# A change to a kernel

A Trainium2 kernel in Tile. Each change is traced through the code before it is run; then its result is given, and at the end why.

## The inputs

From the reference program:

~~~python
D_MODEL = 1024
BATCH = 1
SEQ = 512
DEPTH = 2
N_A_LAYERS = DEPTH // 2
N_B_LAYERS = DEPTH - N_A_LAYERS
MEM_LEN = 256
MEM_HEADS = 4
MEM_HEAD_DIM = 64
MEM_W = MEM_HEADS * MEM_HEAD_DIM
MIX_W = D_MODEL
MAIN_W = MIX_W - MEM_W
GLA_HEADS = 4
GLA_DV = MAIN_W // GLA_HEADS
GLA_DK = GLA_DV // 2
GLA_RANK = 16
GLA_GATE_NORM = 16.0
GLA_CHUNK = 16
NSA_HEADS = 12
NSA_GROUPS = 4
NSA_HEAD_DIM = MAIN_W // NSA_HEADS
NSA_REP = NSA_HEADS // NSA_GROUPS
CMP_BLOCK = 32
CMP_STRIDE = 16
CMP_HIDDEN = 128
SEL_BLOCK = 64
SEL_TOPK = 16
WINDOW = 512
Q_BLOCK = 64
REL_BUCKETS = 32
REL_MAX_DIST = 128
FFN_DIM = 2816
CONV_WIDTH = 3
EPS = 1e-6
GLA_SIZES = (GLA_HEADS * GLA_DK, GLA_HEADS * GLA_DK, GLA_HEADS * GLA_DV, GLA_HEADS * GLA_DV, GLA_RANK, MEM_W)
GLA_IN = sum(GLA_SIZES)
NSA_SIZES = (NSA_HEADS * NSA_HEAD_DIM, NSA_HEADS * 3, MEM_W)
NSA_IN = sum(NSA_SIZES)
SHARED_KV_W = 6 * NSA_GROUPS * NSA_HEAD_DIM
kernel_name = 'hybrid_gla_nsa_yoco_trunk'
~~~

The reference program's inputs, by name, type and shape:

~~~text
x: float32 [1, 512, 1024]
mem: float32 [1, 256, 1024]
norm_mix: float32 [2, 1024]
norm_mem: float32 [2, 1024]
w_mem_kv: float32 [2, 1024, 512]
w_out: float32 [2, 1024, 1024]
norm_ffn: float32 [2, 1024]
w_up: float32 [2, 1024, 5632]
conv_w: float32 [2, 3, 5632]
conv_b: float32 [2, 5632]
w_down: float32 [2, 2816, 1024]
gla_w_in: float32 [1, 1024, 2576]
gla_w_gate_up: float32 [1, 16, 384]
gla_b_gate: float32 [1, 384]
gla_out_norm: float32 [1, 192]
nsa_w_in: float32 [1, 1024, 1060]
kv_norm: float32 [1024]
w_kv_shared: float32 [1024, 1536]
cmp_pos: float32 [2, 32, 64]
cmp_w1: float32 [2, 2048, 128]
cmp_b1: float32 [2, 128]
cmp_w2: float32 [2, 128, 64]
cmp_b2: float32 [2, 64]
rel_bias: float32 [32, 12]
final_norm: float32 [1024]
~~~

## The kernel

This version passes the check below. Parts that the changes do not touch are left out, as marked.

~~~python
import math
from contextlib import ExitStack
import numpy as np
import concourse.bacc as bacc
import concourse.bass as bass
import concourse.tile as tile
from concourse import mybir
from concourse.bass_utils import run_bass_kernel_spmd
from concourse.masks import make_identity
F32 = mybir.dt.float32
FR = mybir.dt.float32r
AF = mybir.ActivationFunctionType
ALU = mybir.AluOpType
AX = mybir.AxisListType
S = 512
D = 1024
KC = 8
MEM = 256
FFN = 2816
NJ = FFN // 128
EPS = 1e-6
BIG = 1e30
GLA_H, DK, DV = 4, 96, 192
V_GAIN = 0
V_TAP = 64
V_CMPB1 = V_TAP + 2 * 44 * 4
V_POS = V_CMPB1 + 2
V_CMPB2 = V_POS + 32
V_GON = V_CMPB2 + 1
V_N = V_GON + 6
def _blocks(w, cols, width=128):
    a = w[:, cols]
    if a.shape[1] < width:
        a = np.concatenate([a, np.zeros((a.shape[0], width - a.shape[1]), a.dtype)], axis=1)
    return a.reshape(-1, 128, width).transpose(1, 0, 2).reshape(128, -1)
# ... lines 36 to 38 left out
    def add(name, a):
        index.setdefault(name, []).append(len(chunks))
        chunks.append(a)
    def moving(name, w, cols, rows):
        a = _blocks(w, cols, len(cols))
        a = a.reshape(128, 8, len(cols))
        for k in range(0, 8, rows):
            add(name, a[:, k:k + rows].reshape(128, -1))
# ... lines 47 to 86 left out
def pack_vectors(i):
# ... lines 88 to 97 left out
    cols.append(np.tile(i["gla_out_norm"][0], 4).reshape(6, 128).T)
# ... lines 99 to 114 left out
    def bucket(d):
        d = np.maximum(d, 0)
        large = 16 + (np.log(np.maximum(d, 1) / 16.0) / math.log(8.0) * 16).astype(np.int64)
        return np.where(d < 16, d, np.minimum(large, 31))
    def onehot(d):
        oh = np.zeros((33, d.size), np.float32)
        oh[np.where(d < 0, 32, bucket(d)), np.arange(d.size)] = 1.0
        return oh
# ... lines 123 to 126 left out
def host_inputs(i):
    wp, index = pack_weights(i)
    gw, nw = i["gla_w_in"][0], i["nsa_w_in"][0]
    arrays = {
# ... lines 131 to 135 left out
        "wgl": np.ascontiguousarray(_blocks(nw, np.arange(768, 804), 36)),
        "gup": np.concatenate([i["gla_w_gate_up"][0], i["gla_w_gate_up"][0], i["gla_b_gate"]]),
        "cw2": np.concatenate([i["cmp_w2"][0], i["cmp_w2"][0], i["cmp_w2"][1]], axis=1),
        "cb2": np.ascontiguousarray(i["cmp_b2"][1:2]),
        "rel": np.ascontiguousarray(i["rel_bias"]),
    }
    arrays.update(shape_constants())
    return arrays, index
class Trunk:
    def __init__(self, nc, tc, ctx, I, out, W):
        self.nc, self.tc, self.I, self.out, self.W = nc, tc, I, out, W
        P = lambda name, bufs, **kw: ctx.enter_context(tc.tile_pool(name=name, bufs=bufs, **kw))
        self.const = P("const", 1)
        self.keep = P("keep", 1)
        self.xp = P("xp", 8)
        self.wraw = P("wraw", 3)
        self.wsp = P("wsp", 3)
        self.tmp = P("tmp", 1)
        self.small = P("small", 4)
        self.psum = P("psum", 1, space=bass.MemoryType.PSUM)
        self.dram = P("dram", 1, space=bass.MemoryType.DRAM)
        self.n = 0
    def t(self, pool, shape, tag, dt=F32, bufs=None):
        self.n += 1
        kw = {} if bufs is None else {"bufs": bufs}
        name = f"{tag}_{self.n}"
        n = math.prod(shape[1:])
        if pool in (self.psum, self.dram, self.small) or n % 64 == 0:
            return pool.tile(shape, dt, tag=tag, name=name, **kw)
        flat = pool.tile([shape[0], (n + 63) // 64 * 64], dt, tag=tag, name=name, **kw)[:, :n]
        dims = "abcd"[:len(shape) - 1]
        return flat.rearrange(f"p ({' '.join(dims)}) -> p {' '.join(dims)}", **dict(zip(dims, shape[1:])))
    def ps(self, tag):
        return self.t(self.psum, [128, 512], tag, bufs={"acc": 2, "sc": 2, "pt": 2, "po": 2}[tag])
    def setup(self):
        nc, I = self.nc, self.I
        self.wlr = self.const.tile([128, 152], F32, tag="wlr", name="wlr")[:, 24:]
        nc.sync.dma_start(self.wlr, I["wlr"])
        self.vec = self.t(self.const, [128, V_N], "vec")
        nc.scalar.dma_start(self.vec, I["vec"])
        self.h = [self.t(self.keep, [128, S], f"h{k}") for k in range(KC)]
        for k in range(KC):
            (nc.scalar if k % 2 else nc.sync).dma_start(self.h[k], I["xT"][128 * k:128 * k + 128, :])
        self.ident = self.t(self.const, [128, 128], "ident")
        make_identity(nc, self.ident)
        self.ones = self.t(self.const, [128, 128], "ones")
        nc.vector.memset(self.ones, 1.0)
        idle = self.ps("pt")
        for _ in range(14):
            nc.tensor.matmul(idle[:, :128], self.ones, self.ones, start=True, stop=True)
        self.mhalf = self.t(self.const, [128, 8], "mhalf")
        nc.scalar.activation(self.mhalf, self.ones[:, :8], AF.Copy, scale=-0.5)
    def gain(self, n, k):
        return self.vec[:, V_GAIN + 8 * n + k:V_GAIN + 8 * n + k + 1]
    def wload(self, i):
        raw = self.t(self.wraw, [128, 1024], "wraw")
        self.nc.sync.dma_start(raw, self.I["wp"][i])
        return raw
    def wget(self, i, gain=None, ks=range(KC)):
        nc = self.nc
        raw = self.wload(i)
        if gain is not None:
            a, n = V_GAIN + 8 * gain + ks[0], len(ks)
            g = self.vec[:, a:a + n].unsqueeze(2).to_broadcast([128, n, 1024 // n])
            v = raw.rearrange("p (k c) -> p k c", k=n)
            nc.gpsimd.tensor_tensor(out=v, in0=v, in1=g, op=ALU.mult)
        wh = self.t(self.wsp, [128, 1024], "wh", FR)
        wl = self.t(self.wsp, [128, 1024], "wl", FR)
        nc.scalar.activation(wh, raw, AF.Copy)
        nc.vector.tensor_tensor(out=wl, in0=raw, in1=wh.bitcast(F32), op=ALU.subtract)
        return wh, wl
    def split(self, src, pool, shape, tag, scale=None):
        hi = self.t(pool, shape, tag + "h", FR)
        lo = self.t(pool, shape, tag + "l", FR)
        self.split_to(hi, lo, src, scale)
        return hi, lo
    def split_to(self, hi, lo, src, scale=None):
        nc = self.nc
        if scale is None:
            nc.scalar.activation(hi, src, AF.Copy)
            nc.vector.tensor_tensor(out=lo, in0=src, in1=hi.bitcast(F32), op=ALU.subtract)
        else:
            nc.scalar.activation(hi, src, AF.Copy, scale=scale)
            nc.vector.scalar_tensor_tensor(out=lo, in0=src, scalar=scale, in1=hi.bitcast(F32), op0=ALU.mult, op1=ALU.subtract)
    def split_x(self, gain, ks=range(KC)):
        for k in ks:
            self.x[k] = self.split(self.h[k], self.xp, [128, S], "x", scale=None if gain is None else self.gain(gain, k))
    def projA(self, ps, w, M=128, N=S, x=None, late=False, at=()):
        wh, wl = w
        x = x or self.x
        steps = [(k, u, i) for k in range(KC) for u, i in ((wh, 0), (wl, 0), (wh, 1))]
        if late:
            steps.sort(key=lambda t: t[1] is wl)
        at = dict(at)
        for n, (k, u, i) in enumerate(steps):
            if n in at:
                at[n]()
            self.nc.tensor.matmul(ps[:M, :N], u[:, M * k:M * k + M], x[k][i][:, :N], start=n == 0, stop=n == 23)
    def projB(self, *a, **kw):
        for _ in self.stepsB(*a, **kw):
            pass
    def stepsB(self, name, first, rows, N, banks, x, gain=None):
        nc = self.nc
        for c in range(KC // rows):
            ks = range(rows * c, rows * c + rows)
            wh, wl = self.wget(self.W[name][first + c], gain, ks)
            for r, k in enumerate(ks):
                xh, xl = x[k]
                a, b = wh[:, N * r:N * r + N], wl[:, N * r:N * r + N]
                for t, ps in enumerate(banks):
                    ts = slice(128 * t, 128 * t + 128)
                    for n, (s_, m_) in enumerate(((xh[:, ts], a), (xh[:, ts], b), (xl[:, ts], a))):
                        nc.tensor.matmul(ps[:, :N], s_, m_, start=k == 0 and n == 0, stop=k == KC - 1 and n == 2)
                    yield
    def sq_step(self, k, src, N, tag=""):
        nc = self.nc
        if k == 0:
            self.sqacc = self.t(self.tmp if not tag else self.mpool, [128, N], "sqacc" + tag, bufs=1)
            nc.scalar.activation(self.sqacc, src, AF.Square)
        else:
            sq = self.t(self.tmp if not tag else self.mpool, [128, N], "sq" + tag, bufs=2)
            nc.scalar.activation(sq, src, AF.Square)
            nc.vector.tensor_tensor(out=self.sqacc, in0=self.sqacc, in1=sq, op=ALU.add)
    def rms_sums(self, N, tag):
        nc, nt = self.nc, N // 128
        ps = self.ps("pt")
        for t in range(nt):
            nc.tensor.matmul(ps[:, t:t + 1], self.sqacc[:, 128 * t:128 * t + 128], self.ones[:, 0:1], start=True, stop=True)
        self.rc = self.t(self.small, [128, nt], "rc" + tag, bufs=2)
        nc.vector.tensor_scalar(self.rc, ps[:, :nt], 1.0 / D, EPS, op0=ALU.mult, op1=ALU.add)
        nc.gpsimd.tensor_tensor(out=self.rc, in0=self.rc, in1=self.mhalf[:, :nt], op=ALU.pow)
    def rms_rows(self, N, tag):
        pb = self.ps("pt")
        for t in range(N // 128):
            self.nc.tensor.transpose(pb[:, 128 * t:128 * t + 128], self.rc[:, t:t + 1].to_broadcast([128, 128]), self.ident)
        self.rb = self.t(self.tmp if not tag else self.mpool, [128, N], "rb" + tag, bufs=1)
        self.nc.scalar.copy(self.rb, pb[:, :N])
    def rms_at(self, first, second, N=S, tag=""):
        return {first: lambda: self.rms_sums(N, tag), second: lambda: self.rms_rows(N, tag)}
    def residual(self, m, ps, gain, split=True):
        nc = self.nc
        nc.vector.tensor_tensor(out=self.h[m], in0=ps, in1=self.h[m], op=ALU.add)
        self.sq_step(m, self.h[m], S)
        if split:
            self.split_x(gain, [m])
    def dup(self, dst, src, lo):
        for r in range(2):
            self.nc.sync.dma_start(dst[64 * r:64 * r + 64], src[lo:lo + 64])
    def stack_k(self, dst, kd):
        nc = self.nc
        nc.scalar.activation(dst, kd, AF.Copy)
        nc.vector.tensor_tensor(out=dst[64:], in0=kd[64:], in1=dst[64:].bitcast(F32), op=ALU.subtract)
    def stack_q(self, qf, pool, qpool, bufs=1):
        out = []
        for hh in range(2):
            qd = self.t(qpool, [128, S], "qd", bufs=2)
            self.dup(qd, qf, 64 * hh)
            out.append([self.t(pool, [128, S], f"Q{c}{hh}", FR, bufs=bufs) for c in "hl"])
            self.split_to(out[hh][0], out[hh][1], qd)
        return out
    def project_q(self, w, rb, pool, bufs=1):
        ps = self.ps("acc")
        self.projA(ps, w)
        qf = self.t(pool, [128, S], "qf", bufs=bufs)
        self.nc.vector.scalar_tensor_tensor(out=qf, in0=ps, scalar=-0.125, in1=rb, op0=ALU.mult, op1=ALU.mult)
        return qf
    def mem_kv(self, l, keep):
        nc, I = self.nc, self.I
        mK = []
        with self.tc.tile_pool(name=f"memp{l}", bufs=2, side="right") as pool:
            mx = []
            self.mpool = pool
            for k in range(KC):
                mt = self.t(pool, [128, MEM], "mt", bufs=3)
                nc.sync.dma_start(mt, I["memT"][128 * k:128 * k + 128, :])
                self.sq_step(k, mt, MEM, "m")
                mh = self.t(pool, [128, MEM], f"mh{k}", FR, bufs=1)
                ml = self.t(pool, [128, MEM], f"ml{k}", FR, bufs=1)
                self.split_to(mh, ml, mt, self.gain(2 + l, k))
                mx.append((mh, ml))
            pk = [self.ps("acc") for _ in range(2)]
            self.projA(pk[0], self.wget(self.W[f"memk{l}"][0]), N=MEM, x=mx, at={12: lambda: self.rms_sums(MEM, "m")})
            self.projA(pk[1], self.wget(self.W[f"memk{l}"][1]), N=MEM, x=mx, at={8: lambda: self.rms_rows(MEM, "m")})
            rc, rb = self.rc, self.rb
            for m in range(2):
                ps = pk[m]
                kf = self.t(pool, [128, MEM], "mkf", bufs=1)
                nc.vector.tensor_tensor(out=kf, in0=ps[:, :MEM], in1=rb, op=ALU.mult)
                for hh in range(2):
                    kd = self.t(pool, [128, MEM], "mkd")
                    self.dup(kd, kf, 64 * hh)
                    K = self.t(keep, [128, MEM], f"mK{2 * m + hh}", FR, bufs=1)
# ... lines 328 to 335 left out
    def mem_att(self, qfs, pool, mK, mV, mo, first, fill, qpool):
        nc = self.nc
        Q, P, PT = {}, {}, {}
# ... lines 339 to 354 left out
        def turn(m, qt):
            ts = slice(128 * qt, 128 * qt + 128)
            if qt == 0:
                PT[m] = [self.t(pool, [128, 2, S], f"mPT{hh}", bufs=1) for hh in range(2)]
            for hh in range(2):
                pt = self.ps("pt")
                for kt in range(2):
                    nc.tensor.transpose(pt[:, 128 * kt:128 * kt + 128], P[m, qt][:, hh, 128 * kt:128 * kt + 128], self.ident)
                eng = nc.vector.tensor_copy if hh else nc.scalar.copy
                eng(PT[m][hh][:, :, ts], pt[:, :256].rearrange("p (k t) -> p k t", k=2))
        def out(m):
            po = self.ps("pt")
            for kt in range(2):
                for hh in range(2):
                    g = 2 * m + hh
                    nc.tensor.matmul(po[64 * hh:64 * hh + 64, :], mV[:, kt, 64 * g:64 * g + 64], PT[m][hh][:, kt, :], start=kt == 0, stop=kt == 1)
            self.split_to(mo[m][0], mo[m][1], po)
        Q[0] = self.stack_q(qfs[0], pool, qpool)
        first()
        for m in range(2):
            for qt in range(4):
                scores(m, qt)
                if m and not qt:
                    out(0)
                if qt == 3 and not m:
                    Q[1] = self.stack_q(qfs[1], pool, qpool)
                if qt:
                    turn(m, qt - 1)
                fill()
            turn(m, 3)
            fill()
        out(1)
    def gla_layer(self):
        nc, I, tc = self.nc, self.I, self.tc
        with ExitStack() as outer:
            pool = outer.enter_context(tc.tile_pool(name="gla", bufs=1))
            mo = [tuple(self.t(pool, [128, S], f"mo{m}{c}", FR) for c in "hl") for m in range(2)]
            qk = self.t(pool, [DK, 4, 2, 4, 128], "qk")
            la2 = self.t(pool, [128, 4, 2, 384], "la2", FR)
            lev = self.t(pool, [128, 512], "lev", FR)
            v = self.t(pool, [128, 4, 768], "v")
            gnh = self.t(pool, [128, 6], "gnh")
            nc.vector.tensor_scalar_mul(gnh, self.vec[:, V_GON:V_GON + 6], 0.5)
            with tc.tile_pool(name="glap", bufs=1) as pp:
                wg = self.t(pp, [128, 8, 32], "wg", FR)
                wlr = self.wlr.rearrange("p (k c) -> p k c", k=8)
                self.split_to(wg[:, :, :16], wg[:, :, 16:], wlr)
                self.split_x(0)
                ps = self.ps("po")
                for k in range(KC):
                    for i in range(2):
                        nc.tensor.matmul(ps[:32], wg[:, k], self.x[k][i], start=k + i == 0, stop=k == KC - 1 and i == 1)
                early = [self.wget(self.W[name][j]) for j, name in ((0, "glak"), (0, "glaq"), (1, "glak"))]
                for k in range(KC):
                    self.sq_step(k, self.h[k], S)
                def queries_keys(i):
                    j, r = divmod(i, 2)
                    if i < 3:
                        qp = qps[i]
                    else:
                        qp = self.ps("sc" if i == 3 else "acc")
                        self.projA(qp, self.wget(self.W[("glak", "glaq")[r]][j]))
                    sc = DK ** -0.5 if r else 1.0
                    for lo, hi, dst in ((0, DK, qk[:, :, r, j, :]), (DK, 128, qk[32 * j:32 * j + 32, :, r, 3, :])):
                        nc.vector.scalar_tensor_tensor(out=dst, in0=qp[lo:hi].rearrange("p (c t) -> p c t", c=4), scalar=sc,
                                                       in1=rb[lo:hi].rearrange("p (c t) -> p c t", c=4), op0=ALU.mult, op1=ALU.mult)
                qps = [self.ps(tag) for tag in ("acc", "acc", "sc")]
                for i in range(3):
                    self.projA(qps[i], early[i], late=i == 0, at=self.rms_at(0, 12) if i == 2 else ())
                rc, rb = self.rc, self.rb
                for i in range(4):
                    queries_keys(i)
                gup = self.t(pp, [128, 384], "gup")
                nc.gpsimd.memset(gup, 0.0)
                nc.sync.dma_start(gup[:33], I["gup"])
                lev0 = self.t(pp, [128, 512], "lev0")
                nc.sync.dma_start(lev0, I["c_lev"])
                lr = self.t(pp, [128, S], "lr")
                nc.gpsimd.memset(lr, 1.0)
                nc.vector.tensor_tensor(out=lr[:32], in0=ps[:32], in1=rb[:32], op=ALU.mult)
                la = self.t(pp, [128, 4, 384], "la")
                lad = self.t(pp, [128, 4, 2, 384], "lad")
                pz = []
                for c in range(4):
                    z = self.ps("pt" if c >= 2 else "po")
                    nc.tensor.matmul(z[:, :384], lr[:, 128 * c:128 * c + 128], gup, start=True, stop=True)
                    nc.scalar.activation(la[:, c, :], z[:, :384], AF.Abs)
                    pz.append(z)
                nc.scalar.activation(la, la, AF.Exp, scale=-1.0)
                nc.scalar.activation(la, la, AF.Ln, bias=self.ones[:, 0:1])
                for c in range(4):
                    nc.vector.scalar_tensor_tensor(out=la[:, c, :], in0=pz[c][:, :384], scalar=0.0, in1=la[:, c, :],
                                                   op0=ALU.min, op1=ALU.subtract)
                for b in range(2):
                    for r in range(2):
                        nc.sync.dma_start(lad[64 * r:64 * r + 64, :, b, :], la[64 * b:64 * b + 64])
                nc.gpsimd.tensor_copy(lev, lev0)
                for i in (4, 5):
                    queries_keys(i)
                for c in range(4):
                    nc.scalar.activation(la2[:, c], lad[:, c], AF.Copy)
                    nc.vector.tensor_tensor(out=la2[64:, c], in0=lad[64:, c], in1=la2[64:, c].bitcast(F32), op=ALU.subtract)
            with tc.tile_pool(name="memk0", bufs=1, side="right") as mk:
                mK, mV = self.mem_kv(0, mk)
                with tc.tile_pool(name="mema0", bufs=1, side="right") as mp:
                    qfs = [self.project_q(self.wget(self.W["glamq"][m]), rb, mp, bufs=2) for m in range(2)]
                    def values():
                        for g, (rows, N) in enumerate(((2, 512), (4, 256))):
                            pv = [self.ps("acc" if t < 2 else "po") for t in range(4)]
                            yield from self.stepsB("glav", 4 * g, rows, N, pv, self.x)
                            for t in range(4):
                                nc.scalar.activation(v[:, t, 512 * g:512 * g + N], pv[t][:, :N], AF.Copy, scale=rc[:, t:t + 1])
                    vs = values()
                    upto = lambda n: lambda: [next(vs, None) for _ in range(n)]
                    self.mem_att(qfs, mp, mK, mV, mo, upto(8), upto(6), mp)
                    for _ in vs:
                        pass
            with tc.tile_pool(name="glac", bufs=2) as cp:
# ... lines 473 to 476 left out
                for C in Cs:
                    nc.gpsimd.memset(C[64:, :64], 0.0)
                sgT = [self.t(cp, [128, S], f"sg{f}", bufs=1) for f in range(6)]
                main = [None] * 6 + mo
                def gates():
                    for f in range(6):
                        wh, wl = self.wget(self.W["glag"][f])
                        ps = self.ps("acc")
                        for k in range(KC):
                            ws = slice(128 * k, 128 * k + 128)
                            xh, xl = self.x[k]
                            for i, (a, b) in enumerate(((wh, xh), (wl, xh), (wh, xl))):
                                nc.tensor.matmul(ps, a[:, ws], b, start=k + i == 0, stop=k == KC - 1 and i == 2)
                                if k < KC - 1 or i < 2:
# ... lines 491 to 497 left out
                def gated(n, fs):
                    for f in fs:
                        pt = self.ps("pt")
                        for i in range(2):
                            nc.tensor.transpose(pt[:, 128 * i:128 * i + 128], v[:, 2 * n + i, 128 * f:128 * f + 128], self.ident)
                        g = sgT[f][:, half(n)]
                        nc.vector.scalar_tensor_tensor(out=g, in0=pt[:, :256], scalar=gnh[:, f:f + 1], in1=g, op0=ALU.mult, op1=ALU.mult)
                def parts(n, fs):
                    for f in fs:
                        if main[f] is None:
                            main[f] = (self.t(self.xp, [128, S], "xh", FR), self.t(self.xp, [128, S], "xl", FR))
                        self.split_to(main[f][0][:, half(n)], main[f][1][:, half(n)], sgT[f][:, half(n)])
                def exps(c, E, h):
                    for b in range(2):
                        pe = self.ps("sc")
                        nc.tensor.matmul(pe[:DK], la2[:, c, b, DK * h:DK * h + DK], lev, start=True, stop=True)
                        nc.scalar.activation(E[:, :, h, 64 * b:64 * b + 64], pe[:DK].rearrange("p (a t) -> p a t", a=8), AF.Exp, scale=1.0 / 16.0)
# ... lines 515 to 536 left out
                def front(c, h, E, x1, tot):
                    pa = self.ps("pt")
# ... lines 539 to 546 left out
                    C = Cs[(4 * c + h) % 3]
# ... lines 548 to 574 left out
                def norm(c, p, ss, pos):
                    for i in range(2):
                        h = 2 * p + i
                        nc.scalar.activation(v[:, c, DV * h:DV * h + DV], pos[i][:, :DV], AF.Copy, scale=ss[:, i:i + 1])
                out_w, out_ps = {}, {}
                def first_parts(m):
                    out_w[m] = self.wget(self.W["out0"][m])
                    out_ps[m] = self.ps("acc" if m < 2 else "sc")
                    yield from self.out_part(out_ps[m], out_w[m], main, (6, 7), True)
                def work():
                    yield from gates()
                    gated(0, (5,))
                    for f in range(6):
                        parts(0, (f,))
                    for m in range(2):
                        yield from first_parts(m)
                    for m in range(2):
                        yield from self.out_part(out_ps[m], out_w[m], main, range(6), False, half(0))
# ... lines 593 to 595 left out
                def norms():
                    while late:
                        norm(*late.pop())
                def backs(c, p, fr, n, now):
                    ss = self.t(self.small, [128, 2], "oss")
                    pos = []
                    for i in range(2):
                        pos.append(back(c, 2 * p + i, *now, fr[i], ss))
                        fill(n)
                    nc.vector.tensor_scalar(ss, ss, 1.0 / DV, EPS, op0=ALU.mult, op1=ALU.add)
                    nc.gpsimd.tensor_tensor(out=ss, in0=ss, in1=self.mhalf[:, :2], op=ALU.pow)
                    late.append((c, p, ss, pos))
# ... lines 608 to 613 left out
                for c in range(4):
# ... lines 615 to 617 left out
                    if more:
                        new = decayed()
                        E = new[0]
# ... lines 621 to 648 left out
                for m in (2, 3):
                    for _ in first_parts(m):
                        pass
                    for _ in self.out_part(out_ps[m], out_w[m], main, range(6), False, half(0)):
                        pass
                norms()
                gated(1, (3, 4, 5))
                parts(1, (3, 4, 5))
                for m in range(4):
                    for _ in self.out_part(out_ps[m], out_w[m], main, range(6), False, half(1)):
                        pass
                    self.residual(m, out_ps[m], 4)
            self.w_out(0, main, first=4)
    def out_part(self, ps, w, main, ks, start, cols=slice(0, S)):
        stop = cols.stop == S and not start
        for k in ks:
            o = slice(128 * k, 128 * k + 128)
            for i, (a, b) in enumerate(((w[0], main[k][0]), (w[1], main[k][0]), (w[0], main[k][1]))):
                self.nc.tensor.matmul(ps[:, cols], a[:, o], b[:, cols], start=start and i == 0 and k == ks[0], stop=stop and k == 5 and i == 2)
                yield
    def w_out(self, l, main, first=0, lead=3):
        ws, banks = {}, {}
        def part(m, ks, start):
            for _ in self.out_part(banks[m], ws[m], main, ks, start):
                pass
        for m in range(first, 8):
            if m == first:
                for n in range(m, m + lead if not first else m + 1):
                    ws[n] = self.wget(self.W[f"out{l}"][n])
                    banks[n] = self.ps("acc" if n - first < 2 else "sc")
                    part(n, (6, 7), True)
            elif m not in ws:
                ws[m] = self.wget(self.W[f"out{l}"][m])
                banks[m] = self.ps("acc")
                part(m, (6, 7), True)
            part(m, range(6), False)
            self.residual(m, banks[m], 4 + l)
    def ffn(self, l, last):
        nc = self.nc
        with self.tc.tile_pool(name=f"ffn{l}", bufs=2) as pool:
            if last:
                self.hg = []
            ah = [self.t(pool, [128, S], f"ah{j}", FR, bufs=1) for j in range(NJ)]
            al = [self.t(pool, [128, S], f"al{j}", FR, bufs=1) for j in range(NJ)]
            for j in range(NJ):
                hc, pu = [], []
                for half in range(2):
                    pu.append(self.ps("acc"))
                    self.projA(pu[half], self.wget(self.W[f"up{l}"][2 * j + half]), at=self.rms_at(0, 12) if j == 0 and half else ())
                if not last and j == 0:
                    self.bias_rows(pool)
                rb = self.rb
                for half in range(2):
                    ps = pu[half]
                    col = V_TAP + 176 * l + 4 * (22 * half + j)
                    tap = lambda i: self.vec[:, col + i:col + i + 1]
                    u = self.t(pool, [128, S], "u")
                    nc.vector.tensor_tensor(out=u, in0=ps, in1=rb, op=ALU.mult)
                    c = self.t(pool, [128, S], f"hc{half}")
                    nc.scalar.activation(c, u, AF.Identity, scale=tap(2), bias=tap(3))
                    nc.vector.scalar_tensor_tensor(out=c[:, 1:], in0=u[:, :S - 1], scalar=tap(1), in1=c[:, 1:], op0=ALU.mult, op1=ALU.add)
                    nc.vector.scalar_tensor_tensor(out=c[:, 2:], in0=u[:, :S - 2], scalar=tap(0), in1=c[:, 2:], op0=ALU.mult, op1=ALU.add)
                    hc.append(c)
                nc.scalar.activation(hc[0], hc[0], AF.Silu)
                nc.vector.tensor_tensor(out=hc[0], in0=hc[0], in1=hc[1], op=ALU.mult)
                self.split_to(ah[j], al[j], hc[0])
            w = None
            for m in range(7 if last else 8):
                ps = self.ps("acc")
                n = 0
                for k in range(NJ):
                    b = m * NJ + k
                    if b % 8 == 0:
                        w = self.wget(self.W[f"down{l}"][b // 8])
                    o = slice(128 * (b % 8), 128 * (b % 8) + 128)
                    for a, x in ((w[0], ah[k]), (w[1], ah[k]), (w[0], al[k])):
                        nc.tensor.matmul(ps, a[:, o], x, start=n == 0, stop=n == 3 * NJ - 1)
                        n += 1
                if last:
                    nc.vector.tensor_tensor(out=self.h[m], in0=ps, in1=self.h[m], op=ALU.add)
                    self.sq_step(m, self.h[m], S)
                    self.hg.append(self.t(self.xp, [128, S], "xh"))
                    nc.scalar.activation(self.hg[m], self.h[m], AF.Copy, scale=self.gain(7, m))
                else:
                    self.residual(m, ps, None)
            if last:
                self.ends(ah, al, w)
    def ends(self, ah, al, w):
        nc = self.nc
        ws, b0 = {7 * NJ // 8: w}, 7 * NJ
        for c in range(b0 // 8 + 1, 22):
            ws[c] = self.wget(self.W["down1"][c])
        h = self.h[7]
        self.hg.append(self.t(self.xp, [128, S], "xh"))
        sq = self.t(self.tmp, [128, S], "sq", bufs=2)
        tile = lambda t: slice(128 * t, 128 * t + 128)
        sums = self.ps("pt")
        turned, rc, last = {}, {}, []
        banks = {(0, 0): "po", (1, 0): "po", (0, 1): "sc", (1, 1): "pt", (2, 0): "acc", (3, 0): "acc", (2, 1): "po", (3, 1): "po"}
        def turn(t, half):
            turned[t, half] = self.ps(banks[t, half])
            for k in range(4 * half, 4 * half + 4):
                ins = nc.tensor.transpose(turned[t, half][:, 128 * (k % 4):128 * (k % 4) + 128], self.hg[k][:, tile(t)], self.ident)
                if last and half:
                    self.tc.add_manual_dep(ins.ins, last[0].ins.name, mybir.DependencyInfo(mybir.DependencyClass.NoSync, mybir.DependencyReason.DATA), reason="order")
        def norm(c):
            for t in (2 * c, 2 * c + 1):
                nc.tensor.matmul(sums[:, t:t + 1], self.sqacc[:, tile(t)], self.ones[:, 0:1], start=True, stop=False)
                last[:] = [nc.tensor.matmul(sums[:, t:t + 1], sq[:, tile(t)], self.ones[:, 0:1], start=False, stop=True)]
            rc[c] = self.t(self.small, [128, 2], "rc", bufs=2)
            nc.vector.tensor_scalar(rc[c], sums[:, 2 * c:2 * c + 2], 1.0 / D, EPS, op0=ALU.mult, op1=ALU.add)
            nc.gpsimd.tensor_tensor(out=rc[c], in0=rc[c], in1=self.mhalf[:, :2], op=ALU.pow)
        def put(c):
            for t in (2 * c, 2 * c + 1):
                y = self.t(self.wraw, [128, D], "wraw") if t < 3 else self.t(self.wsp, [128, D], "wh")
                r = rc[c][:, t - 2 * c:t - 2 * c + 1]
                nc.scalar.activation(y[:, :512], turned[t, 0], AF.Copy, scale=r)
                nc.vector.tensor_scalar_mul(y[:, 512:], turned[t, 1], r)
                if t < 3:
                    nc.sync.dma_start(self.out[tile(t), :], y)
                else:
                    nc.scalar.dma_start(self.out[tile(t), :512], y[:, :512])
                    nc.sync.dma_start(self.out[tile(t), 512:], y[:, 512:])
        def half(c, at):
            cs = slice(256 * c, 256 * c + 256)
            ps = self.ps(("acc", "sc")[c])
            n = 0
            for k in range(NJ):
                if k in at:
                    at[k]()
                wh, wl = ws[(b0 + k) // 8]
                o = slice(128 * ((b0 + k) % 8), 128 * ((b0 + k) % 8) + 128)
                for a, x in ((wh, ah[k]), (wl, ah[k]), (wh, al[k])):
                    nc.tensor.matmul(ps[:, :256], a[:, o], x[:, cs], start=n == 0, stop=n == 3 * NJ - 1)
                    n += 1
            nc.vector.tensor_tensor(out=h[:, cs], in0=ps[:, :256], in1=h[:, cs], op=ALU.add)
            nc.scalar.activation(sq[:, cs], h[:, cs], AF.Square)
            nc.vector.tensor_scalar_mul(self.hg[7][:, cs], h[:, cs], self.gain(7, 7))
        half(0, {14: lambda: turn(0, 0), 18: lambda: turn(1, 0)})
        half(1, {5: lambda: norm(0), 6: lambda: turn(0, 1), 8: lambda: turn(1, 1), 10: lambda: put(0), 14: lambda: turn(2, 0), 18: lambda: turn(3, 0)})
        norm(1)
        turn(2, 1)
        turn(3, 1)
        put(1)
    def bias_rows(self, pool):
        nc, I = self.nc, self.I
        tb = self.t(pool, [33, 12], "tb", bufs=1)
        nc.vector.memset(tb, BIG)
        tb0 = self.t(pool, [32, 12], "tb0", bufs=1)
        nc.scalar.dma_start(tb0, I["rel"])
        nc.vector.tensor_scalar_mul(tb[:32], tb0, -1.0)
        ohr = self.t(pool, [33, 1024], "ohr", bufs=1)
        nc.scalar.dma_start(ohr, I["c_ohr"])
        self.vs = self.t(pool, [12, 1024], "vs", bufs=1)
        for a in range(2):
            ps = self.ps("pt")
            nc.tensor.matmul(ps[:12, :], tb, ohr[:, 512 * a:512 * a + 512], start=True, stop=True)
            nc.vector.tensor_copy(self.vs[:, 512 * a:512 * a + 512], ps[:12, :])
        self.vecd = self.t(self.dram, [12, 1024], "vecd")
        nc.scalar.dma_start(self.vecd, self.vs)
    def nsa_layer(self):
        nc, I, tc = self.nc, self.I, self.tc
        GKV, GMIX = 6, 1
        with ExitStack() as outer:
            pool = outer.enter_context(tc.tile_pool(name="nsa", bufs=1))
            mo = [tuple(self.t(pool, [128, S], f"mo{m}{c}", FR) for c in "hl") for m in range(2)]
            K = [self.t(pool, [128, 2, S], f"K{g}", FR) for g in range(4)]
            V = self.t(pool, [128, 4, 8, 64], "V")
            kcT = self.t(pool, [128, 4, 32], "kcT")
            vcz = [self.t(pool, [128, 2, 64], f"vcz{g}") for g in range(2)]
            for g in range(2):
                nc.gpsimd.memset(vcz[g], 0.0)
            gates = self.t(pool, [128, 4, 36], "gates")
            cmask = self.t(pool, [128, 32], "cmask")
            nc.scalar.dma_start(cmask, I["c_cmask"])
            with tc.tile_pool(name="nsap", bufs=2) as pp:
                T = [self.t(pp, [128, 4, S], f"T{j}", bufs=1) for j in range(2)]
                for j in range(2):
                    pk = []
                    for m in range(2):
                        pk.append(self.ps("acc"))
                        self.projA(pk[m], self.wget(self.W["kvc"][2 * j + m], GKV), at=self.rms_at(0, 12) if m and not j else ())
                    rc, rb = self.rc, self.rb
                    for m in range(2):
                        ps = pk[m]
                        kf = self.t(pp, [128, S], "kf")
                        nc.vector.tensor_tensor(out=kf, in0=ps, in1=rb, op=ALU.mult)
                        for hh in range(2):
                            g = 2 * m + hh
                            nc.sync.dma_start(T[j][0:64, g, :], kf[64 * hh:64 * hh + 64, :])
                            nc.sync.dma_start(T[j][64:128, g, 0:S - 1], kf[64 * hh:64 * hh + 64, 1:S])
                wgl = self.t(pp, [128, 288], "wgl", bufs=1)
                nc.sync.dma_start(wgl, I["wgl"])
                v_ = wgl.rearrange("p (k c) -> p k c", k=8)
                nc.gpsimd.tensor_tensor(out=v_, in0=v_, in1=self.vec[:, V_GAIN + 8 * GMIX:V_GAIN + 8 * GMIX + 8].unsqueeze(2).to_broadcast([128, 8, 36]),
                                        op=ALU.mult)
                w = self.t(pp, [128, 8, 100], "wglf", FR, bufs=1)
                nc.gpsimd.memset(w.bitcast(F32), 0.0)
                self.split_to(w[:, :, :36], w[:, :, 64:], v_)
                both = self.t(pp, [100, 36], "both", bufs=1)
                nc.gpsimd.memset(both, 0.0)
                for lo in (0, 64):
                    nc.gpsimd.tensor_copy(both[lo:lo + 36], self.ident[lo:lo + 36, lo:lo + 36])
                ps = self.ps("acc")
                for k in range(KC):
                    for i in range(2):
                        nc.tensor.matmul(ps[:100], w[:, k], self.x[k][i], start=k + i == 0, stop=k == KC - 1 and i == 1)
                gt = self.t(pp, [100, S], "gt", bufs=1)
                nc.vector.tensor_tensor(out=gt, in0=ps[:100], in1=rb[:100], op=ALU.mult)
                ps = self.ps("pt")
# ... lines 859 to 887 left out
                for j in range(2):
                    w1 = [self.wload(self.W[f"cmpw1{j}"][c]) for c in range(2)]
                    TP = []
# ... lines 891 to 914 left out
                    ps = self.ps("pt")
# ... lines 916 to 930 left out
            qp = outer.enter_context(tc.tile_pool(name="nsaq", bufs=1))
# ... lines 932 to 934 left out
            def pe(ins):
                if last:
                    tc.add_manual_dep(ins.ins, last[0].ins.name, mybir.DependencyInfo(mybir.DependencyClass.NoSync, mybir.DependencyReason.DATA),
                                      reason="order")
                last[:] = [ins]
# ... lines 940 to 969 left out
            def scores(s):
                a, qts = steps[s]
                for hh in range(2):
# ... lines 973 to 975 left out
                    for j, qt in enumerate(qts):
                        n = 128 * (qt + 1)
                        ts = slice(128 * qt, 128 * qt + 128)
                        P = Ps[a, qt, hh] = self.t(wp, [128, 2, n], f"P{qt}", bufs=2)
                        bias = bass.AP(tensor=st.tensor, offset=st.offset + 383 + n, ap=[st.ap[0], [-1, n]])
                        mn = self.t(self.small, [128, 2], "smn", bufs=6)
                        for brs in ((0, 1),) if qt < 2 else ((0,), (1,)):
# ... lines 983 to 989 left out
                            if qt == qts[1] and brs[-1]:
# ... lines 991 to 994 left out
                                for i, t in enumerate(qts):
                                    P = Ps[a, t, hh]
# ... lines 997 to 999 left out
            with ExitStack() as ms:
                mk = ms.enter_context(tc.tile_pool(name="memk1", bufs=1, side="right"))
                mK, mV = self.mem_kv(1, mk)
                wp = outer.enter_context(tc.tile_pool(name="nsaw", bufs=1))
                mp = ms.enter_context(tc.tile_pool(name="mema1", bufs=1, side="right"))
                qfs = [self.project_q(self.wget(self.W["nsamq"][m], GMIX), rb, mp, bufs=2) for m in range(2)]
                def values():
                    pv = [self.ps("acc" if t < 2 else "po") for t in range(4)]
                    yield from self.stepsB("nsav", 0, 2, 512, pv, self.x, GKV)
                    for t in range(4):
                        nc.scalar.activation(V[:, t], pv[t].rearrange("p (a d) -> p a d", d=64), AF.Copy, scale=rc[:, t:t + 1])
# ... lines 1011 to 1031 left out
            with tc.tile_pool(name="nsac", bufs=2) as cp:
# ... lines 1033 to 1065 left out
                    pt = self.ps("pt")
# ... lines 1067 to 1070 left out
                def weights_t(s):
                    a, qts = steps[s]
                    for hh in range(2):
                        for qt in qts:
                            n = 128 * (qt + 1)
                            P = Ps.pop((a, qt, hh))
                            PT = PTs[a, qt, hh] = self.t(cp, [128, 2, n], f"PT{qt}")
# ... lines 1078 to 1085 left out
                def values(s):
# ... lines 1087 to 1090 left out
                    for qt in qts:
                        ts = slice(128 * qt, 128 * qt + 128)
                        T = [PTs.pop((a, qt, hh)) for hh in range(2)]
# ... lines 1094 to 1139 left out
    def build(self):
        nc = self.nc
        self.x = [None] * KC
        self.setup()
        self.gla_layer()
        self.ffn(0, False)
        self.nsa_layer()
        self.ffn(1, True)
def build(arrays, index):
    nc = bacc.Bacc("TRN2", target_bir_lowering=False, num_devices=1)
    I = {n: nc.dram_tensor(f"in_{n}", a.shape, mybir.dt.from_np(a.dtype), kind="ExternalInput").ap() for n, a in arrays.items()}
    out = nc.dram_tensor("out", (S, D), F32, kind="ExternalOutput").ap()
    with tile.TileContext(nc) as tc, ExitStack() as ctx:
        Trunk(nc, tc, ctx, I, out, index).build()
    return nc
def kernel(**inputs):
    arrays, index = host_inputs({k: np.asarray(v) for k, v in inputs.items()})
    nc = build(arrays, index)
    r = run_bass_kernel_spmd(nc, [{f"in_{n}": a for n, a in arrays.items()}], core_ids=[0])
    return np.ascontiguousarray(r.results[0]["out"])[None]
~~~

## The check

Each version is built for the chip and then run in the instruction-level simulator with its race detector on. The run must end, and the outputs must be finite and agree with the reference within bounds. A version can fail by a data race, a semaphore race, a deadlock, NaN or inf, wrong values, a read of memory that it has not written, or a refusal by the build. The simulator fills memory that was never written with NaN and refuses most reads of bytes that still belong to an earlier tile. Tile gives a tile its slot at its first write; tiles of one tag take their slots in the order in which the code first writes them, while other ready work may be reordered; a deadlock over slots is found when the kernel is built.

## Change 1, to the kernel above

~~~diff
--- before.py
+++ after.py
@@ -183,6 +183,8 @@
         idle = self.ps("pt")
         for _ in range(14):
             nc.tensor.matmul(idle[:, :128], self.ones, self.ones, start=True, stop=True)
+        self.ones_d = self.t(self.const, [128, 128], "ones_d", FR)
+        nc.scalar.activation(self.ones_d, self.ones, AF.Copy, scale=1.0 / D)
         self.mhalf = self.t(self.const, [128, 8], "mhalf")
         nc.scalar.activation(self.mhalf, self.ones[:, :8], AF.Copy, scale=-0.5)
     def gain(self, n, k):
@@ -247,7 +249,7 @@
                     for n, (s_, m_) in enumerate(((xh[:, ts], a), (xh[:, ts], b), (xl[:, ts], a))):
                         nc.tensor.matmul(ps[:, :N], s_, m_, start=k == 0 and n == 0, stop=k == KC - 1 and n == 2)
                     yield
-    def sq_step(self, k, src, N, tag=""):
+    def sq_step(self, k, src, N, tag="", wide=False):
         nc = self.nc
         if k == 0:
             self.sqacc = self.t(self.tmp if not tag else self.mpool, [128, N], "sqacc" + tag, bufs=1)
@@ -255,7 +257,10 @@
         else:
             sq = self.t(self.tmp if not tag else self.mpool, [128, N], "sq" + tag, bufs=2)
             nc.scalar.activation(sq, src, AF.Square)
-            nc.vector.tensor_tensor(out=self.sqacc, in0=self.sqacc, in1=sq, op=ALU.add)
+            if wide and k == 1:
+                nc.vector.scalar_tensor_tensor(out=self.sqacc, in0=self.sqacc, scalar=EPS * D / 128, in1=sq, op0=ALU.add, op1=ALU.add)
+            else:
+                nc.vector.tensor_tensor(out=self.sqacc, in0=self.sqacc, in1=sq, op=ALU.add)
     def rms_sums(self, N, tag):
         nc, nt = self.nc, N // 128
         ps = self.ps("pt")
@@ -270,12 +275,21 @@
             self.nc.tensor.transpose(pb[:, 128 * t:128 * t + 128], self.rc[:, t:t + 1].to_broadcast([128, 128]), self.ident)
         self.rb = self.t(self.tmp if not tag else self.mpool, [128, N], "rb" + tag, bufs=1)
         self.nc.scalar.copy(self.rb, pb[:, :N])
+    def rms_wide(self):
+        nc = self.nc
+        parts = (self.t(self.tmp, [128, S], "sq", FR, bufs=2), self.t(self.tmp, [128, S], "sq", FR, bufs=2))
+        self.split_to(*parts, self.sqacc)
+        ps = self.ps("pt")
+        for i, p in enumerate(parts):
+            nc.tensor.matmul(ps, self.ones_d, p, start=i == 0, stop=i == 1)
+        self.rb = self.t(self.tmp, [128, S], "rb", bufs=1)
+        nc.gpsimd.tensor_tensor(out=self.rb, in0=ps, in1=self.mhalf[:, 0:1].to_broadcast([128, S]), op=ALU.pow)
     def rms_at(self, first, second, N=S, tag=""):
         return {first: lambda: self.rms_sums(N, tag), second: lambda: self.rms_rows(N, tag)}
     def residual(self, m, ps, gain, split=True):
         nc = self.nc
         nc.vector.tensor_tensor(out=self.h[m], in0=ps, in1=self.h[m], op=ALU.add)
-        self.sq_step(m, self.h[m], S)
+        self.sq_step(m, self.h[m], S, wide=gain is not None)
         if split:
             self.split_x(gain, [m])
     def dup(self, dst, src, lo):
@@ -396,14 +410,16 @@
             gnh = self.t(pool, [128, 6], "gnh")
             nc.vector.tensor_scalar_mul(gnh, self.vec[:, V_GON:V_GON + 6], 0.5)
             with tc.tile_pool(name="glap", bufs=1) as pp:
-                wg = self.t(pp, [128, 8, 32], "wg", FR)
+                wg = self.t(pp, [128, 8, 96], "wg", FR)
                 wlr = self.wlr.rearrange("p (k c) -> p k c", k=8)
-                self.split_to(wg[:, :, :16], wg[:, :, 16:], wlr)
+                nc.gpsimd.memset(wg.bitcast(F32), 0.0)
+                self.split_to(wg[:, :, :16], wg[:, :, 16:32], wlr)
+                nc.gpsimd.tensor_copy(wg[:, :, 64:], wg[:, :, :32].bitcast(F32))
                 self.split_x(0)
                 ps = self.ps("po")
                 for k in range(KC):
                     for i in range(2):
-                        nc.tensor.matmul(ps[:32], wg[:, k], self.x[k][i], start=k + i == 0, stop=k == KC - 1 and i == 1)
+                        nc.tensor.matmul(ps[:96], wg[:, k], self.x[k][i], start=k + i == 0, stop=k == KC - 1 and i == 1)
                 early = [self.wget(self.W[name][j]) for j, name in ((0, "glak"), (0, "glaq"), (1, "glak"))]
                 for k in range(KC):
                     self.sq_step(k, self.h[k], S)
@@ -426,18 +442,25 @@
                     queries_keys(i)
                 gup = self.t(pp, [128, 384], "gup")
                 nc.gpsimd.memset(gup, 0.0)
-                nc.sync.dma_start(gup[:33], I["gup"])
+                for lo in (0, 64):
+                    nc.sync.dma_start(gup[lo:lo + 33], I["gup"])
+                gus = self.split(gup[:97], pp, [97, 384], "gup")
                 lev0 = self.t(pp, [128, 512], "lev0")
                 nc.sync.dma_start(lev0, I["c_lev"])
                 lr = self.t(pp, [128, S], "lr")
                 nc.gpsimd.memset(lr, 1.0)
-                nc.vector.tensor_tensor(out=lr[:32], in0=ps[:32], in1=rb[:32], op=ALU.mult)
+                lrs = self.t(pp, [128, S], "lrs", FR)
+                for lo in (0, 64):
+                    nc.vector.tensor_tensor(out=lr[lo:lo + 32], in0=ps[lo:lo + 32], in1=rb[lo:lo + 32], op=ALU.mult)
+                nc.scalar.activation(lrs[:97], lr[:97], AF.Copy)
+                nc.vector.tensor_tensor(out=lrs[64:97], in0=lr[64:97], in1=lrs[64:97].bitcast(F32), op=ALU.subtract)
                 la = self.t(pp, [128, 4, 384], "la")
                 lad = self.t(pp, [128, 4, 2, 384], "lad")
                 pz = []
                 for c in range(4):
                     z = self.ps("pt" if c >= 2 else "po")
-                    nc.tensor.matmul(z[:, :384], lr[:, 128 * c:128 * c + 128], gup, start=True, stop=True)
+                    for i, g in enumerate(gus):
+                        nc.tensor.matmul(z[:, :384], lrs[:97, 128 * c:128 * c + 128], g, start=i == 0, stop=i == 1)
                     nc.scalar.activation(la[:, c, :], z[:, :384], AF.Abs)
                     pz.append(z)
                 nc.scalar.activation(la, la, AF.Exp, scale=-1.0)
@@ -694,7 +717,7 @@
                 hc, pu = [], []
                 for half in range(2):
                     pu.append(self.ps("acc"))
-                    self.projA(pu[half], self.wget(self.W[f"up{l}"][2 * j + half]), at=self.rms_at(0, 12) if j == 0 and half else ())
+                    self.projA(pu[half], self.wget(self.W[f"up{l}"][2 * j + half]), at={4: self.rms_wide} if j == 0 and half else ())
                 if not last and j == 0:
                     self.bias_rows(pool)
                 rb = self.rb
@@ -792,17 +815,25 @@
         put(1)
     def bias_rows(self, pool):
         nc, I = self.nc, self.I
-        tb = self.t(pool, [33, 12], "tb", bufs=1)
-        nc.vector.memset(tb, BIG)
-        tb0 = self.t(pool, [32, 12], "tb0", bufs=1)
-        nc.scalar.dma_start(tb0, I["rel"])
-        nc.vector.tensor_scalar_mul(tb[:32], tb0, -1.0)
-        ohr = self.t(pool, [33, 1024], "ohr", bufs=1)
-        nc.scalar.dma_start(ohr, I["c_ohr"])
+        tb = self.t(pool, [128, 128], "tb", bufs=1)
+        nc.vector.memset(tb, 0.0)
+        tb0 = self.t(pool, [128, 12], "tb0", bufs=1)
+        oh0 = self.t(self.wraw, [128, 1024], "wraw")
+        nc.gpsimd.memset(oh0, 0.0)
+        for lo in (0, 64):
+            nc.scalar.dma_start(tb0[lo:lo + 32], I["rel"])
+            nc.scalar.dma_start(oh0[lo:lo + 33], I["c_ohr"])
+            nc.vector.memset(tb[lo + 32:lo + 33, :12], BIG)
+            nc.vector.tensor_scalar_mul(tb[lo:lo + 32, :12], tb0[lo:lo + 32], -1.0)
+        tbs = self.t(pool, [128, 128], "tbs", FR, bufs=1)
+        nc.scalar.activation(tbs[:97], tb[:97], AF.Copy)
+        nc.vector.tensor_tensor(out=tbs[64:97], in0=tb[64:97], in1=tbs[64:97].bitcast(F32), op=ALU.subtract)
+        ohr = self.t(self.wsp, [128, 1024], "wh", FR)
+        nc.scalar.activation(ohr[:97], oh0[:97], AF.Copy)
         self.vs = self.t(pool, [12, 1024], "vs", bufs=1)
         for a in range(2):
             ps = self.ps("pt")
-            nc.tensor.matmul(ps[:12, :], tb, ohr[:, 512 * a:512 * a + 512], start=True, stop=True)
+            nc.tensor.matmul(ps, tbs[:97], ohr[:97, 512 * a:512 * a + 512], start=True, stop=True)
             nc.vector.tensor_copy(self.vs[:, 512 * a:512 * a + 512], ps[:12, :])
         self.vecd = self.t(self.dram, [12, 1024], "vecd")
         nc.scalar.dma_start(self.vecd, self.vs)
~~~

### Trace

1. Hunks in order.
 - `setup`: new const tile `ones_d`, [128,128] FR, written on ScalarE with scale 1/D.
 - `sq_step`: new flag `wide`; at k == 1 the add becomes a three-operand add with `EPS * D / 128`.
 - `rms_wide`: two `sq` tiles (FR), one `pt` bank, two matmuls, an `rb` tile, and a GpSimd `pow`.
 - `residual`: passes `wide=gain is not None`.
 - `gla_layer`: `wg` grows from 32 to 96 columns, the matmul output from 32 to 96 rows; `gup` is loaded twice and split; `lrs` is new; the gate matmul becomes two passes.
 - `ffn`: for j == 0, half 1, `at={4: self.rms_wide}` replaces sums and rows.
 - `bias_rows`: `tb`, `tb0`, `oh0`, `tbs` and `ohr` are reshaped; tags `wraw` and `wh` are borrowed.

2. `ones_d`. `self.ones` is filled by `nc.vector.memset(self.ones, 1.0)` before the new activation reads it. 1/1024 is a power of two, so rounding to FR loses nothing. Const grows by 512 bytes per partition. Closed.

3. Does epsilon appear exactly once on each path? With `wide`, every partition of `sqacc` gains 1e-6 * 1024 / 128 = 8e-6. The matmul with `ones_d` sums 128 partitions: 128 * 8e-6 / 1024 = 1e-6, which is EPS. The residuals called with gains 4 (GLA output) and 4 + l (`w_out`) feed `ffn`, which now uses `rms_wide`. The residual at the end of `ffn(0)` passes None, so `wide` is False, and its consumer in `nsa_layer` is still `rms_at`, where `rms_sums` adds EPS. The last `ffn` calls `sq_step` directly with the default, and `ends` adds EPS in `norm`. No path has it twice or not at all. The values agree.

4. `wg` in `gla_layer`. Per k, 96 columns: 0:16 high part, 16:32 low part, 32:64 zero from the memset, 64:96 a copy of 0:32. The memset precedes `split_to` and the copy follows it, and Tile tracks those overlaps. `wg[:, k]` is [128,96]. Output `ps[:96]` is one bank, 512 fp32 columns. Rows 64:96 therefore repeat rows 0:32. Growth is 8 * 64 * 4 = 2048 bytes; the total of that pool and its surroundings cannot be formed from the printed lines.

5. `gup` and `lr`. `gup` is zeroed over 128 rows, then rows 0:33 and 64:97 receive the input, which has 16 + 16 + 1 = 33 rows. `lr` is all ones; rows 0:32 and 64:96 are overwritten, so rows 32 and 96 hold the 1.0 for the bias. Are rows 33 to 63 harmful? `lr` is 1.0 there and `gup` is 0, so each product is 0. After `lrs[64:97]` becomes the remainder, row 96 holds 1 - 1 = 0, and the bias counts once per pass through row 32. Contraction: high `lr` times (high + low) `gup`, plus low `lr` times the same. That is the full product. Slices start at partitions 0 and 64, and both inputs of each VectorE op share a start quadrant. `lrs[97:]` is never written, and the matmul reads only `lrs[:97]`. Closed.

6. `bias_rows`. `tb` is zeroed; rows 32 and 96 get BIG in 12 columns, rows 0:32 and 64:96 the negated `rel`. `tb0` is written in rows 0:32 and 64:96 and read only there. `tbs` rows 64:97 become the remainder, finite even for BIG. `oh0` is zeroed and loaded in rows 0:33 and 64:97, so rows 33:64 contribute zero. The one-hot values are exact in FR. Columns 12:128 of `tbs` are zero, so the whole bank is written and only `ps[:12, :]` is read. Tag sizes for `wraw` and `wh` match, [128,1024] at 4 bytes. The slot cycle is three deep, with one extra tile in each, and each is released after its last reader. No cycle shows.

7. `rms_wide`, first part. Both `sq` tiles share tag `sq`, bufs=2. The previous holders are squares whose last reader is the add into `sqacc`, which comes before. `split_to` writes the high part on ScalarE and the remainder on VectorE from `sqacc`; the matmuls read `ones_d` and each part with start on i == 0 and stop on i == 1. The output is 512 fp32 columns, one bank. The open `acc` group of `projA` sits in another tile, and two live PSUM tiles do not share a bank. The two `pt` buffers have earlier readers that finish independently. Closed.

8. `rms_wide`, last line: `nc.gpsimd.tensor_tensor(out=self.rb, in0=ps, in1=self.mhalf[:, 0:1].to_broadcast([128, S]), op=ALU.pow)`. Which memory is `in0`? `ps = self.ps("pt")` allocates from `self.psum`, the pool made with `space=bass.MemoryType.PSUM`. So a GpSimd instruction takes a PSUM operand. In `rms_sums`, by contrast, VectorE first moves the bank into `self.rc` in SBUF, and GpSimd takes `pow` on SBUF operands only. The engine is named explicitly, so Tile has no freedom to reroute it as it has with an engine-agnostic op. The Trainium skill's page "PSUM — Partial Sum Buffer" states that GpSimd has no read or write port to PSUM and that the back end's verifier fails any GpSimd op with a PSUM operand.

9. Is that line reached? `ffn(0, False)` at j == 0, half == 1 passes `{4: self.rms_wide}` to `projA`, whose loop over n from 0 to 23 calls `at[4]()` at n == 4. `build` always calls `ffn(0, False)`. The instruction is therefore always emitted, twice in total (l = 0 and l = 1), independent of schedule or data.

10. Remaining places. `rb` at tag `rb`, [128,512] F32, matches the shape of the earlier tile of that tag, and `self.rb` is set before `rb = self.rb` in `ffn`. The `rms_at` calls left in `gla_layer`, `mem_kv` and `nsa_layer` keep their own `rc`; `ffn` reads no `rc`. The lines left out of `gates`, `back` and others are not needed for this finding.

11. Weighing. The arithmetic of epsilon, the doubled gate operands and the bias rows holds. One fault is certain on every schedule: the GpSimd `pow` reading a PSUM bank in `rms_wide`. It is an illegal operand, met when the kernel is built and before any value is computed. The forecast is that the build refuses the kernel.

Verdict before the run: the build refuses it (chance of passing: 3 in 100).

### Result

The version was refused by the build.

~~~text
ValueError: I-2754 (InstTensorTensor): ins[0], tensor 'pt_561_2750', is in PSUM, which the Pool engine (nc.gpsimd) cannot read or write, and the compiler refuses it. Issue this instruction on nc.vector or nc.scalar, or give it a tensor in SBUF
  line 1176, in build: self.ffn(0, False)
  line 720, in ffn: self.projA(pu[half], self.wget(self.W[f"up{l}"][2 * j + half]), at={4: self.rms_wide} if j == 0 and half else ())
  line 234, in projA: at[n]()
  line 286, in rms_wide: nc.gpsimd.tensor_tensor(out=self.rb, in0=ps, in1=self.mhalf[:, 0:1].to_broadcast([128, S]), op=ALU.pow)
~~~

## Trying a fix

Step 8 found this fault: `pt_561_2750`, `ins[0]` of I-2754, is `ps` in `rms_wide`, a PSUM operand on Pool. A repair must move it through ScalarE or VectorE into SBUF; `self.rb` can hold it. Other printed GpSimd `pow` lines already read SBUF.

~~~diff
--- before.py
+++ after.py
@@ -284,5 +284,6 @@
             nc.tensor.matmul(ps, self.ones_d, p, start=i == 0, stop=i == 1)
         self.rb = self.t(self.tmp, [128, S], "rb", bufs=1)
-        nc.gpsimd.tensor_tensor(out=self.rb, in0=ps, in1=self.mhalf[:, 0:1].to_broadcast([128, S]), op=ALU.pow)
+        nc.scalar.copy(self.rb, ps)
+        nc.gpsimd.tensor_tensor(out=self.rb, in0=self.rb, in1=self.mhalf[:, 0:1].to_broadcast([128, S]), op=ALU.pow)
     def rms_at(self, first, second, N=S, tag=""):
         return {first: lambda: self.rms_sums(N, tag), second: lambda: self.rms_rows(N, tag)}
~~~

ScalarE now reads the bank and GpSimd takes only SBUF operands; the in-place `pow` has the same form as the one on `self.rc`. No tile or byte is added. The first refusal stopped the build in `ffn(0, False)`, so `bias_rows`, the slot order and the total of SBUF with the larger `wg`, `gup` parts and `lrs` are still untested. The printed sizes and the epsilon arithmetic make a pass likely. Chance of passing: 85 in 100.

The patched version passed the check.

The pass confirms that the build accepts the `pow` once its operand is in SBUF, and that the values stay within the bounds, though the patched version was not run on a chip. The patch cures the fault: the illegal operand is gone. The try says that a repair must move the operand into SBUF; the message also offers issuing the instruction on `nc.vector` or `nc.scalar`, and no run tried that. It adds one ScalarE copy and gives up the direct read of the bank, but keeps the rest of the change. The larger tiles and `bias_rows` passed only together; no run tested either alone. No other printed line shows the same slip.

## Why change 1 failed

The deciding rule is that GpSimd can neither read nor write PSUM; the Trainium skill's PSUM page gives it, and the build enforces it. Before the change `rms_sums` kept to it: VectorE's `tensor_scalar` brought the sums into `self.rc` in SBUF, and GpSimd took the power there. `rms_rows` spread the result through PSUM and let ScalarE copy it out.

On a chip. The build refuses this version, so no program exists and nothing reaches a chip.

The trace in hindsight. The forecast was right. Step 8 decided it, and step 9 showed that the call is always emitted. Two side remarks are inexact, and neither bears on the verdict. Step 10 lists `mem_kv` among the `rms_at` calls, but `mem_kv` passes `self.rms_sums` and `self.rms_rows` in its own lambdas. Step 1 calls `oh0` and `tbs` reshaped, but both are new tiles. The recounts hold: 128 * 8e-6 / 1024 = 1e-6, 8 * 64 * 4 = 2048 bytes for `wg`, and 512 bytes for `ones_d`. Step 4 left the space total open. The patched version keeps the larger `wg`, the added split parts of `gup`, `lrs` and the `bias_rows` tiles, so its pass settles that space and the slot question of step 6 in the build. It also supports the epsilon and doubled-row arithmetic of steps 3, 5 and 6 within the check's bounds. The trace named no second fault, and the run showed none.

To carry over. When a change adds a GpSimd op or gives one a new operand, input or output, trace each operand to its pool. If one is in PSUM, either bring the data through SBUF with VectorE or ScalarE, or issue the op on an engine that can access PSUM and supports it.
